# A change to a kernel

A Trainium2 kernel in raw Bass. Each change is traced through the code before it is run; then its result is given, and at the end why.

## The inputs

From the reference program:

~~~python
D_MODEL = 1024
BATCH = 1
SEQ = 256
DEPTH = 2
HEAD_DIM = 64
BLOCK = 128
SB_HEADS = 4
SB_WIDTH = SB_HEADS * HEAD_DIM
RW_HEADS = 4
RW_WIDTH = RW_HEADS * HEAD_DIM
DECAY_LORA = 64
AAA_LORA = 64
GATE_LORA = 160
RW_GN_EPS = 64e-5
SW_HEADS = 8
SW_KV_HEADS = 2
SW_WIDTH = SW_HEADS * HEAD_DIM
SW_KV_WIDTH = SW_KV_HEADS * HEAD_DIM
WINDOW = 128
MIX_WIDTH = SB_WIDTH + RW_WIDTH + SW_WIDTH
RW_IN_SIZES = (RW_WIDTH, RW_WIDTH, RW_WIDTH, DECAY_LORA, AAA_LORA, GATE_LORA)
RW_IN_WIDTH = 3 * RW_WIDTH + DECAY_LORA + AAA_LORA + GATE_LORA
IN_SIZES = (SB_WIDTH, SB_WIDTH, SB_WIDTH, RW_IN_WIDTH, SW_WIDTH, SW_KV_WIDTH, SW_KV_WIDTH)
IN_WIDTH = 3 * SB_WIDTH + RW_IN_WIDTH + SW_WIDTH + 2 * SW_KV_WIDTH
D_FF = 2816
NORM_EPS = 1e-6
kernel_name = "hybrid_sb_rwkv7_swa_macaron"
_drawn_inputs = setup_inputs
def setup_inputs(seed: int = 0) -> dict:
    key = jax.random.key(seed)
    ks = iter(jax.random.split(key, 32))
    nrm = lambda shape, s: jax.random.normal(next(ks), shape, jnp.float32) * s
    L, D = DEPTH, D_MODEL
    gain = lambda shape: 1.0 + nrm(shape, 0.05)
    return {
        "x": jax.random.normal(next(ks), (BATCH, SEQ, D), jnp.float32),
        "ffn1_norm": gain((L, D)),
        "ffn1_w_in": nrm((L, D, 2 * D_FF), D ** -0.5),
        "ffn1_w_out": nrm((L, D_FF, D), D_FF ** -0.5),
        "mix_norm": gain((L, D)),
        "mix_w_in": nrm((L, D, IN_WIDTH), D ** -0.5),
        "mix_w_out": nrm((L, MIX_WIDTH, D), MIX_WIDTH ** -0.5),
        "rw_mu": jax.random.uniform(next(ks), (L, RW_IN_WIDTH), jnp.float32),
        "rw_w0": nrm((L, RW_WIDTH), 0.5),
        "rw_w_up": nrm((L, DECAY_LORA, RW_WIDTH), 0.5 * DECAY_LORA ** -0.5),
        "rw_a0": nrm((L, RW_WIDTH), 0.5),
        "rw_a_up": nrm((L, AAA_LORA, RW_WIDTH), 0.5 * AAA_LORA ** -0.5),
        "rw_g_up": nrm((L, GATE_LORA, RW_WIDTH), GATE_LORA ** -0.5),
        "rw_k_k": 0.85 + nrm((L, RW_WIDTH), 0.05),
        "rw_k_a": 1.0 + nrm((L, RW_WIDTH), 0.05),
        "rw_r_k": nrm((L, RW_HEADS, HEAD_DIM), 0.1),
        "rw_gn_g": gain((L, RW_WIDTH)),
        "rw_gn_b": nrm((L, RW_WIDTH), 0.02),
        "sw_sinks": nrm((L, SW_HEADS), 0.5),
        "ffn2_norm": gain((L, D)),
        "ffn2_w_in": nrm((L, D, 2 * D_FF), D ** -0.5),
        "ffn2_w_out": nrm((L, D_FF, D), D_FF ** -0.5),
        "final_norm": gain((D,)),
    }
def setup_inputs(seed=0):
    import zlib
    import numpy as np
    out = dict(_drawn_inputs(seed))
    spreads = {}
    factors = {'rw_k_k': 8.0, 'rw_k_a': 2.7, 'rw_gn_g': 2.948, 'rw_gn_b': 8.0, 'sw_sinks': 2.701}
    for name, (base, spread) in spreads.items():
        noise = np.random.default_rng([zlib.crc32(name.encode()), seed]).standard_normal(out[name].shape)
        drawn = base * np.exp(spread * noise) if base else spread * noise
        out[name] = __import__('jax').numpy.asarray(drawn.astype(out[name].dtype))
    for name, factor in factors.items():
        out[name] = (out[name] * factor).astype(out[name].dtype)
    return out
~~~

## The kernel

This version passes the check below. Parts that the changes do not touch are left out, as marked.

~~~python
from contextlib import ExitStack
import concourse.bass as bass
from concourse import mybir
ALU = mybir.AluOpType
ACT = mybir.ActivationFunctionType
AX_X = mybir.AxisListType.X
F32 = mybir.dt.float32
F32R = mybir.dt.float32r
BF16 = mybir.dt.bfloat16
P = 128
BANK = 512
NORM_EPS = 1e-6
GN_EPS = 64e-5
WINDOW = 128
HD = 64
# ... lines 16 to 20 left out
):
    _, T, D = x.shape
    DEPTH, F, _ = ffn1_w_out.shape
    TT = T // P
    KT = D // P
    GW = 2 * P
    NG = F // GW
    C = rw_w0.shape[1]
    CT = C // P
    NH = C // HD
    SB = NH * HD
    LORA = rw_w_up.shape[1]
    GATE = rw_g_up.shape[1]
    GH = GATE // 2
# ... lines 35 to 37 left out
    SCALE = HD ** -0.5
    E05 = 0.6065306597126334
    assert T == 2 * P and F % GW == 0 and CT == 2 and NH == 4 and LORA == 64
    RW0 = 3 * SB
    SW0 = RW0 + 3 * C + 2 * LORA + GATE
    IN_COLS = [
        (RW0 + 3 * C, 2 * LORA + GATE),
# ... lines 45 to 51 stand in the diff
    NIN = len(IN_COLS)
# ... lines 53 to 61 stand in the diff
        def sb(name, shape, dt=F32):
            return ctx.enter_context(nc.sbuf_tensor(name, shape, dt))
        class Signal:
            def __init__(self, name, per_layer, before=0, step=1):
                self.sem = ctx.enter_context(nc.semaphore(name))
# ... lines 67 to 79 left out
        x_sb = sb("x_sb", [P, TT, D])
        xs = sb("xs", [P, TT, D])
        gain = sb("gain", [P, D])
        ssq = sb("ssq", [P, TT])
        meansq = sb("meansq", [P, TT])
        rstd = sb("rstd", [P, TT])
# ... lines 86 to 88 left out
        act_hi = sb("act_hi", [P, KT, T], F32R)
        act_lo = sb("act_lo", [P, KT, T], F32R)
        raw = [sb(f"raw{s}", [P, PIECE[s]]) for s in range(SLOTS)]
        w_hi = [sb(f"w_hi{s}", [P, PIECE[s]], F32R) for s in range(SLOTS)]
        w_lo = [sb(f"w_lo{s}", [P, PIECE[s]], F32R) for s in range(SLOTS)]
        silu = sb("silu", [P, 2 * T])
# ... lines 95 to 100 stand in the diff
        head_ones = sb("head_ones", [P, P])
        head_of = sb("head_of", [P, 2])
        before = sb("before", [P, 3 * P], BF16)
# ... lines 104 to 110 left out
        p_mug = sb("p_mug", [GH, 2])
# ... lines 112 to 144 left out
        vx = sb("vx", [P, CT, T])
# ... lines 146 to 174 left out
        sbq = sb("sbq", [P, CT, T])
        sbk = view(vx[:].rearrange("p c t -> p (c t)"), 0, CT, T)
        sbv = view(low, 4 * T, TT, SB)
        xs_flat = xs[:].rearrange("p t d -> p (t d)")
# ... lines 179 to 186 left out
        sw_neg = sb("sw_neg", [P, 2, SWH])
        sw_es = sb("sw_es", [P, 2, SWH])
# ... lines 189 to 195 stand in the diff
        slots_free = ctx.enter_context(nc.semaphore("slots_free"))
        x_loaded = ctx.enter_context(nc.semaphore("x_loaded"))
        stored = ctx.enter_context(nc.semaphore("stored"))
        loaded = [Signal(f"loaded{s}", USES[s], step=16) for s in range(SLOTS)]
        hi_ready = [Signal(f"hi_ready{s}", USES[s]) for s in range(SLOTS)]
        split_ready = [Signal(f"split_ready{s}", USES[s], before=1) for s in range(SLOTS)]
        used = [Signal(f"used{s}", USES[s], before=1) for s in range(SLOTS)]
# ... lines 203 to 206 left out
        x_ready = Signal("x_ready", NORMS * TT, before=TT)
        ssq_ready = Signal("ssq_ready", NORMS * TT)
        rstd_ready = Signal("rstd_ready", NORMS * TT)
        xs_ready = Signal("xs_ready", NORMS * TT, before=1)
        xt_ready = Signal("xt_ready", NORMS * 4)
        act_hi_ready = Signal("act_hi_ready", NORMS * 4)
        act_ready = Signal("act_ready", NORMS * 4)
        silu_ready = Signal("silu_ready", 2 * NG)
        hid_ready = Signal("hid_ready", 2 * NG)
        hid_hi_ready = Signal("hid_hi_ready", 2 * NG)
        hid_split = Signal("hid_split", 2 * NG)
        y_ready = Signal("y_ready", NORMS)
# ... lines 219 to 221 left out
        proj_out = Signal("proj_out", NIN)
        gate_out = Signal("gate_out", 1)
        zeroed = Signal("zeroed", 6)
        shifted = Signal("shifted", 5)
# ... lines 226 to 284 left out
        pair_split = Signal("pair_split", TILE_PAIRS)
        rwt_out = Signal("rwt_out", TT)
# ... lines 287 to 295 stand in the diff
            return t[:].rearrange("p a b -> p (a b)")
        block = ctx.enter_context(nc.Block())
        @block.sync
        def _(sp):
            def gain_load(layer, norm, w):
                sp.wait_ge(slots_free, 1)
                sp.wait_ge(*xs_ready(layer, norm * TT))
# ... lines 303 to 311 stand in the diff
                col = slot * F + i * GW
                load(layer, slot, ffn_use(ffn, slot, i), block3(raw[slot], KT, GW),
# ... lines 314 to 320 stand in the diff
                load_in(layer, ffn, w_in, 0, 1)
                load_in(layer, ffn, w_in, 1, 1)
                load_down(layer, ffn, w_out, 0)
                with sp.Fori(1, NG - 1) as i:
                    load_in(layer, ffn, w_in, 0, i + 1)
                    load_in(layer, ffn, w_in, 1, i + 1)
                    load_down(layer, ffn, w_out, i)
                load_down(layer, ffn, w_out, NG - 1)
            def param_loads(layer):
                def par(dst, src):
                    sp.dma_start(dst, src).then_inc(params.sem, 16)
                rkv = slice(0, 3 * C)
                wa = slice(3 * C, 3 * C + 2 * LORA)
# ... lines 334 to 344 left out
                par(g_up[:], rw_g_up.rearrange("l (j p) c -> l p j c", p=GH)[layer, :, :, :])
# ... lines 346 to 348 left out
            def mixer_loads(layer):
                w_in = mix_w_in.rearrange("l (k p) c -> l p k c", p=P)
                w_out = mix_w_out.rearrange("l (k p) c -> l p k c", p=P)
                for m in range(NMIX):
# ... lines 353 to 359 stand in the diff
            with sp.Fori(0, DEPTH) as layer:
                gain_load(layer, 0, row(ffn1_norm, layer))
                ffn_loads(layer, 0, ffn1_w_in, ffn1_w_out)
                gain_load(layer, 1, row(mix_norm, layer))
                param_loads(layer)
                mixer_loads(layer)
# ... lines 366 to 374 stand in the diff
            def const(instruction):
                n_const[0] += 1
# ... lines 377 to 380 left out
            def rstd_of(layer, norm, chained_at=None):
                for t in range(TT):
                    pool.wait_ge(*ssq_ready(layer, norm * TT + t + 1))
                    ms = meansq[:, t:t + 1]
                    pool_chain.link(pool, layer if chained_at is None else chained_at,
                                    pool.tensor_tensor(ms, ssq[:, t:t + 1], eps[:, 0:1], ALU.add))
                    pool.tensor_tensor(rstd[:, t:t + 1], ms, minus_half[:, 0:1], ALU.pow) \
                        .then_inc(rstd_ready.sem, 1)
# ... lines 389 to 413 left out
            for i, n in enumerate(LEVELS):
                first = level_mask[:, i, :].rearrange("p (b r u) -> p b r u", r=2, u=n)[:, :, 0, :]
# ... lines 416 to 428 left out
            pool.memset(gn_eps[:], GN_EPS).then_inc(consts_ready, 1)
            pool.wait_ge(consts_ready, 1)
            def mixer(layer):
# ... lines 432 to 453 left out
                pool.tensor_tensor(
# ... lines 455 to 457 left out
                    ALU.mult).then_inc(bonus_v_ready.sem, 1)
# ... lines 459 to 464 left out
            with pool.Fori(0, DEPTH) as layer:
# ... lines 466 to 471 left out
        def _(act):
            def hi(layer, slot, use, n):
                act.wait_ge(*loaded[slot](layer, use + 1))
                act.wait_ge(*used[slot](layer, use))
# ... lines 476 to 494 stand in the diff
                    n = ffn * NG + i
                    act.wait_ge(*used[0](layer, ffn_use(ffn, 0, i) + 1))
# ... lines 497 to 517 stand in the diff
            def mixer(layer):
                def project_out(m, dst, src, scale=1.0):
                    piece_out(layer, m)
                    act.activation(dst, src, ACT.Copy, scale=scale).then_inc(proj_out.sem, 1)
                    if m + SLOTS < NMIX:
                        mix_hi(layer, m + SLOTS)
                def two(b):
                    return bank[b][:].rearrange("p (c t) -> p c t", c=2)
                piece_out(layer, 0)
                act.copy(gate_p[:, :, 1:], bank[2][0:GH, :].rearrange("p (c t) -> p c t", c=2)) \
                    .then_inc(gate_out.sem, 1)
                project_out(0, lora_p[:, 1:], bank[0][:, 0:T])
                project_out(1, k_p[:, :, 1:], two(1))
# ... lines 531 to 533 left out
                act.activation(sig_g[:], xg[:], ACT.Tanh, scale=0.5).then_inc(sig_ready.sem, 1)
                project_out(2, r_p[:, :, 1:], two(0))
                act.wait_ge(*params_pool(layer, 2))
                for n, s in ((0, sig_w), (1, sig_a)):
                    act.wait_ge(*lora_out(layer, n + 1))
                    for c in range(CT):
                        ins = act.activation(s[:, c, :], bank[3 + n][:, c * T:(c + 1) * T], ACT.Tanh,
                                             bias=p_half[:, n, c:c + 1], scale=0.5)
                    ins.then_inc(sig_ready.sem, 1)
# ... lines 543 to 554 stand in the diff
                act.wait_ge(*g_out(layer, 1))
                act.copy(g_tok[:], two(2)).then_inc(g_ready.sem, 1)
                project_out(7, swq[:, 0:2, :], two(1), SCALE)
                project_out(8, swq[:, 2:4, :], two(0), SCALE)
                piece_out(layer, 9)
                act_chain.link(act, layer, act.copy(swk[:, 0, :], bank[1][:, 0:T]))
                for half in range(2):
                    act.dma_start(swk[half * HD:(half + 1) * HD, 1, :],
                                  swk[(1 - half) * HD:(2 - half) * HD, 0, :]).then_inc(swk_swapped.sem, 16)
                project_out(9, swv[:], bank[1][:, T:].rearrange("p (c t) -> p c t", c=TT))
                act.wait_ge(*bk_out(layer, 1))
                act.copy(bk_tok[:], two(3)).then_inc(bk_ready.sem, 1)
# ... lines 567 to 582 left out
                def tiles_hi(pair, k0, n_out, signal):
                    act.wait_ge(*signal(layer, n_out))
                    act.copy(act_hi[:, k0:k0 + 2, :], two(0)).then_inc(pair_hi.sem, 1)
# ... lines 586 to 593 left out
                def sw_turn(h):
# ... lines 595 to 598 left out
                    act.copy(sw_pt[:, i, :], bank[6 + i][:, 0:3 * P]).then_inc(swt_ready.sem, 1)
                for slot in range(NSLOT):
                    for what, h in SLOT[slot]:
                        if what == "sbz":
                            sb_log(h)
                        elif what == "sbi":
                            sb_exp(h)
                        elif what == "sbout":
                            tiles_hi(0, 0, NH, sbo_out)
                        elif what == "swmax":
                            sw_sink()
                        elif what == "swe":
                            sw_exp(h)
                        elif what == "swt":
                            sw_turn(h)
# ... lines 614 to 619 stand in the diff
                sa_out_(0)
                sa_out_(1)
                for q in range(TT):
                    act.wait_ge(*rwt_out(layer, q + 1))
                    act.copy(act_hi[:, 2:4, q * P:(q + 1) * P],
                             bank[6 + q][:, 0:2 * P].rearrange("p (c t) -> p c t", c=CT)) \
                        .then_inc(rwt_hi.sem, 1)
# ... lines 627 to 641 stand in the diff
            def lo(layer, slot, use, n):
                dve.wait_ge(*hi_ready[slot](layer, use + 1))
                dve.tensor_tensor(w_lo[slot][:, 0:n], raw[slot][:, 0:n],
                                  w_hi[slot][:, 0:n].bitcast(F32), ALU.subtract) \
# ... lines 646 to 678 stand in the diff
                    dve.wait_ge(*silu_ready(layer, n + 1))
                    dve.wait_ge(*used[1](layer, ffn_use(ffn, 1, i) + 1))
                    if not isinstance(i, int) or i > 0:
                        dve.wait_ge(*hid_split(layer, n))
# ... lines 683 to 712 stand in the diff
                def shift(n, dst, src, mu):
                    dve.wait_ge(*shifted(layer, n))
                    for c, m in enumerate(mu):
                        at = (slice(None), c) if len(mu) > 1 else (slice(None),)
                        cur = src[:, c, 1:] if len(mu) > 1 else src[:, 1:]
                        ins = dve.scalar_tensor_tensor(dst[at], dst[at], m, cur, ALU.mult, ALU.add)
# ... lines 719 to 730 left out
                dve.tensor_tensor(kk_sq[:], kkr[:], kkr[:], ALU.mult).then_inc(kk_sq_ready.sem, 1)
# ... lines 732 to 773 left out
                dve.tensor_tensor(km[:], chunks(kd), neg[:], ALU.mult).then_inc(chan_ready.sem, 1)
# ... lines 775 to 797 left out
                for q in range(TT):
# ... lines 799 to 801 left out
                    dve.tensor_tensor(inv_t[:, mat4(q), :], over4(ident[:]), inv_t[:, mat4(q), :],
                                      ALU.subtract).then_inc(inv_ready.sem, 1)
# ... lines 804 to 821 left out
                def sw_bias(h):
                    slope = 2.0 ** (-8.0 * (h + 1) / SWH)
                    dve.wait_ge(*swz_out(layer, h + 1))
                    dve.scalar_tensor_tensor(sw_p[:, h, :], dist[:], -slope, bank[6 + h % NZ][:, 0:3 * P],
                                             ALU.mult, ALU.add).then_inc(swz_ready.sem, 1)
# ... lines 827 to 831 left out
                def sw_maxima():
# ... lines 833 to 836 left out
                    dve.tensor_tensor(sw_es[:], sinks[:].unsqueeze(1).to_broadcast([P, 2, SWH]), sw_max[:],
                                      ALU.subtract).then_inc(sw_max_ready.sem, 1)
                def sw_norm(half):
                    hs = slice(4 * half, 4 * half + 4)
                    dve.wait_ge(*swe_ready(layer, 4 * half + 4))
# ... lines 842 to 849 left out
                for slot in range(NSLOT):
                    lev, phase = slot // 2 + 1, slot % 2
                    for q in range(TT):
# ... lines 853 to 860 left out
                        else:
# ... lines 862 to 865 left out
                            dve.tensor_tensor(inv_t[:, mat4(q), :], inv_t[:, mat4(q), :],
                                              four(bank[2 + q]), ALU.subtract).then_inc(inv_ready.sem, 1)
# ... lines 868 to 900 left out
                def gate_heads(q):
# ... lines 902 to 908 left out
                    dve.tensor_tensor(y_c[:, q, :], y_c[:, q, :], g_tok[:, q, :], ALU.mult) \
# ... lines 910 to 913 left out
                for h in range(NH):
                    c, ch = h // 2, slice(HD * (h % 2), HD * (h % 2) + HD)
                    ins = dve.tensor_scalar(s0[ch, c, h % 2, :],
                                            bank[1][ch, BANK - C + c * HD:BANK - C + (c + 1) * HD],
                                            hop_decay[ch, c:c + 1], None, ALU.mult)
                ins.then_inc(s0_ready.sem, 1)
                group_norm(0)
# ... lines 921 to 926 stand in the diff
                    dve.wait_ge(*rwt_hi(layer, q + 1))
                    dst = (slice(None), slice(2, 4), slice(q * P, (q + 1) * P))
                    dve.tensor_tensor(act_lo[dst], bank[6 + q][:, 0:2 * P].rearrange("p (c t) -> p c t", c=CT),
                                      act_hi[dst].bitcast(F32), ALU.subtract).then_inc(rwt_split.sem, 1)
            for s in range(SLOTS):
                dve.engine_nop().then_inc(split_ready[s].sem, 1)
                dve.engine_nop().then_inc(used[s].sem, 1)
            dve.engine_nop().then_inc(xs_ready.sem, 1)
            dve.engine_nop().then_inc(slots_free, 1)
# ... lines 936 to 949 stand in the diff
                    .then_inc(params_pool.sem, 1)
# ... lines 951 to 961 stand in the diff
                w, a = [t[w_at] for t in w_parts], [t[x_at] for t in x_parts]
                for n, (i, j) in enumerate(((0, 0), (0, 1), (1, 0))):
                    lhs, rhs_ = (w[i], a[j]) if w_stationary else (a[i], w[j])
                    ins = pe.matmul(out_, lhs, rhs_, start=first and n == 0, stop=last and n == 2)
                return ins
            def weights(slot, n, width):
# ... lines 968 to 1028 stand in the diff
                    pe.wait_ge(*split_ready[slot](layer, use + 1))
# ... lines 1030 to 1048 stand in the diff
                    for c in range(CT):
                        ins = pe.matmul(bank[3 + n][:, c * T:(c + 1) * T], wa_up[w, c * P:(c + 1) * P], r,
                                        start=True, stop=True)
                    ins.then_inc(lora_out.sem, 1)
                two_tiles(3)
# ... lines 1054 to 1056 left out
                two_tiles(4)
# ... lines 1058 to 1070 left out
                slot, done, b = piece(6)
                for t in range(TT):
                    ins = token_major(slot, 256, 0, SB, t, b[:, t * SB:(t + 1) * SB])
                ins.then_inc(done, 1)
# ... lines 1075 to 1087 left out
                slot, done, b = piece(9)
# ... lines 1089 to 1091 left out
                ins.then_inc(done, 1)
# ... lines 1093 to 1204 left out
                def project_back(m, t):
                    slot, use = mix_use(m)
                    k0 = OUT_KT[m - NIN]
                    if t == 0:
                        pe.wait_ge(*split_ready[slot](layer, use + 1))
                    for half in range(2):
                        for j in range(2):
                            ins = parts(Y_B[2 * t + half][:], weights(slot, 2, D), act_parts,
                                        (ALL, j, slice(half * BANK, (half + 1) * BANK)),
                                        (ALL, k0 + j, slice(t * P, (t + 1) * P)),
                                        m == NIN and j == 0, m == NMIX - 1 and j == 1, False)
                    if t == 0:
                        if m == NMIX - 1:
                            ins.then_inc(y_ready.sem, 1)
                    else:
                        ins.then_inc(used[slot].sem, 1)
# ... lines 1221 to 1274 left out
                project_back(10, 0)
                solve(0)
                project_back(10, 1)
                next_state()
                read_out(0)
                project_back(11, 0)
                solve_rhs(1)
                project_back(11, 1)
                solve(1)
# ... lines 1284 to 1299 stand in the diff
    [("sbz", 0), ("sbz", 1)],
    [("sbi", 0), ("sbi", 1)],
# ... lines 1302 to 1332 left out
~~~

## The check

Each version is built for the chip and then run in the instruction-level simulator with its race detector on. The run must end, and the outputs must be finite and agree with the reference within bounds. A version can fail by a data race, a semaphore race, a deadlock, NaN or inf, wrong values, a read of memory that it has not written, or a refusal by the build. The simulator fills memory that was never written with NaN and refuses most reads of bytes that still belong to an earlier tile.

## Change 1, to the kernel above

~~~diff
--- before.py
+++ after.py
@@ -45,7 +45,7 @@
         (RW0 + C, C),
         (RW0, C),
         (RW0 + 2 * C, C),
-        (0, SB), (SB, SB), (2 * SB, SB),
+        (SB, SB), (0, SB), (2 * SB, SB),
         (SW0, 256), (SW0 + 256, 256),
         (SW0 + 512, 256),
     ]
@@ -53,9 +53,11 @@
     OUT_KT = [0, 4, 6, 2]
     NMIX = NIN + len(OUT_KT)
     SLOTS = 3
-    MIX_USES = [len(range(s, NMIX, SLOTS)) for s in range(SLOTS)]
-    USES = [2 * NG + m for m in MIX_USES]
-    PIECE = [KT * max(n for _, n in IN_COLS[s::SLOTS]) for s in range(SLOTS)]
+    FFN_USES = [NG + 1, NG, NG - 1]
+    MIX_SLOT = [(m + 1) % SLOTS for m in range(NMIX)]
+    MIX_USES = [MIX_SLOT.count(s) for s in range(SLOTS)]
+    USES = [2 * f + m for f, m in zip(FFN_USES, MIX_USES)]
+    PIECE = [KT * max([n for (_, n), at in zip(IN_COLS, MIX_SLOT) if at == s]) for s in range(SLOTS)]
     NORMS = 3
     ctx = ExitStack()
     with ctx:
@@ -95,6 +97,7 @@
         hid = sb("hid", [P, 2 * T])
         hid_hi = sb("hid_hi", [P, 2, T], F32R)
         hid_lo = sb("hid_lo", [P, 2, T], F32R)
+        last_hi, last_lo = [t[:, 0:2 * TT, P:] for t in (act_hi, act_lo)]
         ident = sb("ident", [P, P])
         ones = sb("ones", [P, P])
         suffix = sb("suffix", [P, P])
@@ -189,7 +192,7 @@
         sw_den = sb("sw_den", [P, 2, SWH])
         bank = [ctx.enter_context(nc.psum_tensor(f"bank{i}", [P, BANK], F32)) for i in range(8)]
         GATE_B, UP_B, Y_B = bank[0], bank[1], bank[2:6]
-        TR_B = [bank[6], bank[7], bank[0], bank[1]]
+        TR_B = bank[6:8]
         consts = ctx.enter_context(nc.semaphore("consts"))
         ident_ready = ctx.enter_context(nc.semaphore("ident_ready"))
         consts_ready = ctx.enter_context(nc.semaphore("consts_ready"))
@@ -287,9 +290,14 @@
         rwt_hi = Signal("rwt_hi", TT)
         rwt_split = Signal("rwt_split", TT)
         def mix_use(m):
-            return m % SLOTS, NG + m // SLOTS
+            slot = MIX_SLOT[m]
+            return slot, FFN_USES[slot] + MIX_SLOT[:m].count(slot)
         def ffn_use(ffn, slot, i):
-            return (0 if ffn == 0 else NG + MIX_USES[slot]) + i
+            return (0 if ffn == 0 else FFN_USES[slot] + MIX_USES[slot]) + i
+        def down_slot(i):
+            return (0, NG) if isinstance(i, int) and i == NG - 1 else (2, i)
+        def ffn_order(ffn):
+            return (1, 0) if ffn == 0 else (0, 1)
         def block3(t, n, width):
             return t[:, 0:n * width].rearrange("p (k c) -> p k c", k=n)
         def wide(t):
@@ -303,9 +311,13 @@
                 sp.dma_start(gain[:], w.to_broadcast([P, D])).then_inc(gain_loaded.sem, 16)
             def row(w, layer):
                 return w[bass.ds(layer, 1), :]
-            def load(layer, slot, use, dst, src):
+            def raw_free(layer, *pieces):
                 sp.wait_ge(slots_free, 1)
-                sp.wait_ge(*split_ready[slot](layer, use))
+                for wait in [split_ready[slot](layer, use) for slot, use in pieces]:
+                    sp.wait_ge(*wait)
+            def load(layer, slot, use, dst, src, free=False):
+                if not free:
+                    raw_free(layer, (slot, use))
                 sp.dma_start(dst, src).then_inc(loaded[slot].sem, 16)
             def load_in(layer, ffn, w, slot, i):
                 src = w.rearrange("l (k p) c -> l p k c", p=P)
@@ -314,7 +326,8 @@
                      src[layer, :, :, bass.ds(col, GW)])
             def load_down(layer, ffn, w, i):
                 src = w.rearrange("l (g k p) c -> l p g k c", k=2, p=P)
-                load(layer, 2, ffn_use(ffn, 2, i), block3(raw[2], 2, D), src[layer, :, i, :, :])
+                slot, use = down_slot(i)
+                load(layer, slot, ffn_use(ffn, slot, use), block3(raw[slot], 2, D), src[layer, :, i, :, :])
             def ffn_loads(layer, ffn, w_in, w_out):
                 load_in(layer, ffn, w_in, 0, 0)
                 load_in(layer, ffn, w_in, 1, 0)
@@ -353,7 +366,10 @@
                     slot, use = mix_use(m)
                     if m < NIN:
                         c0, n = IN_COLS[m]
-                        load(layer, slot, use, block3(raw[slot], KT, n), w_in[layer, :, :, c0:c0 + n])
+                        if IN_COLS[m + 1:m + 2] == [(0, SB)]:
+                            raw_free(layer, mix_use(m), mix_use(m + 1))
+                        load(layer, slot, use, block3(raw[slot], KT, n),
+                             w_in[layer, :, :, c0:c0 + n], free=(0, SB) in IN_COLS[m:m + 2])
                     else:
                         kt = OUT_KT[m - NIN]
                         load(layer, slot, use, block3(raw[slot], 2, D), w_out[layer, :, kt:kt + 2, :])
@@ -366,9 +382,10 @@
                 gain_load(layer, 2, row(ffn2_norm, layer))
                 ffn_loads(layer, 1, ffn2_w_in, ffn2_w_out)
             gain_load(DEPTH, 0, final_norm.rearrange("(a d) -> a d", a=1))
-            sp.wait_ge(*xs_ready(DEPTH, TT))
-            sp.dma_start(out.rearrange("b (t p) d -> p (b t) d", p=P), xs[:]).then_inc(stored, 16)
-            sp.wait_ge(stored, 16)
+            for t in range(TT):
+                sp.wait_ge(*xs_ready(DEPTH, t + 1))
+                sp.dma_start(out[0, t * P:(t + 1) * P, :], xs[:, t, :]).then_inc(stored, 16)
+            sp.wait_ge(stored, 16 * TT)
         @block.gpsimd
         def _(pool):
             n_const = [0]
@@ -476,19 +493,20 @@
                 act.copy(w_hi[slot][:, 0:n], raw[slot][:, 0:n]).then_inc(hi_ready[slot].sem, 1)
             def ffn_hi(layer, ffn, slot, i):
                 hi(layer, slot, ffn_use(ffn, slot, i), KT * GW)
+            def down_hi(layer, ffn, i):
+                slot, use = down_slot(i)
+                ffn_hi(layer, ffn, slot, use)
             def mix_hi(layer, m):
                 slot, use = mix_use(m)
                 hi(layer, slot, use, KT * IN_COLS[m][1] if m < NIN else 2 * D)
-            def norm_squares(layer, norm):
-                for t in range(TT):
-                    act.wait_ge(*x_ready(layer, (norm - 1) * TT + t + 1))
-                    act.activation(xs[:, t, :], x_sb[:, t, :], ACT.Square, scale=D ** -0.5,
-                                   accum_out=ssq[:, t:t + 1]).then_inc(ssq_ready.sem, 1)
-            def norm_hi(layer, norm):
-                for b in range(4):
-                    t, k0 = b // 2, 4 * (b % 2)
-                    act.wait_ge(*xt_ready(layer, norm * 4 + b + 1))
-                    act.copy(act_hi[:, k0:k0 + 4, t * P:(t + 1) * P],
+            def norm_squares(layer, norm, t):
+                act.wait_ge(*x_ready(layer, (norm - 1) * TT + t + 1))
+                act.activation(xs[:, t, :], x_sb[:, t, :], ACT.Square, scale=D ** -0.5,
+                               accum_out=ssq[:, t:t + 1]).then_inc(ssq_ready.sem, 1)
+            def norm_hi(layer, norm, t):
+                for b in range(2):
+                    act.wait_ge(*xt_ready(layer, norm * 4 + 2 * t + b + 1))
+                    act.copy(act_hi[:, 4 * b:4 * b + 4, t * P:(t + 1) * P],
                              TR_B[b][:].rearrange("p (k t) -> p k t", k=4)).then_inc(act_hi_ready.sem, 1)
             def ffn(layer, ffn):
                 def gate(i):
@@ -497,21 +515,17 @@
                     if not isinstance(i, int) or i > 0:
                         act.wait_ge(*hid_ready(layer, n))
                     act.activation(silu[:], GATE_B[:], ACT.Silu).then_inc(silu_ready.sem, 1)
-                ffn_hi(layer, ffn, 0, 0)
-                norm_squares(layer, 2 * ffn)
-                ffn_hi(layer, ffn, 1, 0)
-                norm_hi(layer, 2 * ffn)
                 gate(0)
                 ffn_hi(layer, ffn, 0, 1)
                 ffn_hi(layer, ffn, 1, 1)
                 with act.Fori(1, NG - 1) as i:
-                    ffn_hi(layer, ffn, 2, i - 1)
+                    down_hi(layer, ffn, i - 1)
                     gate(i)
                     ffn_hi(layer, ffn, 0, i + 1)
                     ffn_hi(layer, ffn, 1, i + 1)
-                ffn_hi(layer, ffn, 2, NG - 2)
+                down_hi(layer, ffn, NG - 2)
                 gate(NG - 1)
-                ffn_hi(layer, ffn, 2, NG - 1)
+                down_hi(layer, ffn, NG - 1)
             def piece_out(layer, m):
                 slot, use = mix_use(m)
                 act.wait_ge(*used[slot](layer, use + 1))
@@ -543,12 +557,12 @@
                 project_out(3, v_p[:, :, 1:], two(1))
                 act.wait_ge(*kk_max(layer, 1))
                 act.activation(kk_norm[:], kk_norm[:], ACT.Sqrt).then_inc(kk_sqrt.sem, 1)
-                project_out(4, sbq[:], two(0), SCALE)
+                project_out(4, sbk[:], two(0))
                 act.wait_ge(*cum_ready(layer, 2))
                 act.activation(pos[:], cumc[:], ACT.Exp, scale=-1.0).then_inc(decay_ready.sem, 1)
                 act.activation(neg[:], cumc[:, :, 1:], ACT.Exp).then_inc(decay_ready.sem, 1)
                 act.activation(hop_decay[:], hop[:], ACT.Exp, scale=-1.0).then_inc(decay_ready.sem, 1)
-                project_out(5, sbk[:], two(1))
+                project_out(5, sbq[:], two(1), SCALE)
                 act.wait_ge(*v_out(layer, 1))
                 act.copy(v_tok[:], two(5)).then_inc(v_ready.sem, 1)
                 project_out(6, sbv[:], two(0))
@@ -614,6 +628,7 @@
                         elif what == "swout":
                             tiles_hi(1 + h, 4 + 2 * h, 4 * (h + 1), swo_out)
                 mix_hi(layer, 13)
+                ffn_hi(layer, 1, ffn_order(1)[0], 0)
                 def sa_out_(q):
                     act.wait_ge(*sa_out(layer, q + 1))
                     act.copy(sa[:, q, :], bank[7][:, 0:C]).then_inc(sa_ready.sem, 1)
@@ -627,15 +642,29 @@
             for t in range(TT):
                 act.dma_start(x_sb[:, t, :], x[0, t * P:(t + 1) * P, :]).then_inc(x_loaded, 16)
             with act.Fori(0, DEPTH) as layer:
+                ffn_hi(layer, 0, ffn_order(0)[0], 0)
+                norm_squares(layer, 0, 0)
+                norm_hi(layer, 0, 0)
+                norm_squares(layer, 0, 1)
+                ffn_hi(layer, 0, ffn_order(0)[1], 0)
+                norm_hi(layer, 0, 1)
                 ffn(layer, 0)
                 mix_hi(layer, 0)
+                norm_squares(layer, 1, 0)
                 mix_hi(layer, 1)
-                norm_squares(layer, 1)
+                norm_hi(layer, 1, 0)
+                norm_squares(layer, 1, 1)
+                norm_hi(layer, 1, 1)
                 mix_hi(layer, 2)
-                norm_hi(layer, 1)
                 mixer(layer)
+                norm_squares(layer, 2, 0)
+                ffn_hi(layer, 1, ffn_order(1)[1], 0)
+                norm_hi(layer, 2, 0)
+                norm_squares(layer, 2, 1)
+                norm_hi(layer, 2, 1)
                 ffn(layer, 1)
-            norm_squares(DEPTH, 0)
+            for t in range(TT):
+                norm_squares(DEPTH, 0, t)
             act_chain.ended()
         @block.vector
         def _(dve):
@@ -646,33 +675,35 @@
                     .then_inc(split_ready[slot].sem, 1)
             def ffn_lo(layer, ffn, slot, i):
                 lo(layer, slot, ffn_use(ffn, slot, i), KT * GW)
+            def down_lo(layer, ffn, i):
+                slot, use = down_slot(i)
+                ffn_lo(layer, ffn, slot, use)
             def mix_lo(layer, m):
                 slot, use = mix_use(m)
                 lo(layer, slot, use, KT * IN_COLS[m][1] if m < NIN else 2 * D)
-            def norm_scale(layer, norm):
+            def norm_scale(layer, norm, t):
                 dve.wait_ge(*gain_loaded(layer, norm + 1))
-                for t in range(TT):
-                    dve.wait_ge(*rstd_ready(layer, norm * TT + t + 1))
-                    dve.scalar_tensor_tensor(xs[:, t, :], x_sb[:, t, :], rstd[:, t:t + 1], gain[:],
-                                             ALU.mult, ALU.mult).then_inc(xs_ready.sem, 1)
-            def norm_lo(layer, norm):
-                for b in range(4):
-                    t, k0 = b // 2, 4 * (b % 2)
-                    dst = (slice(None), slice(k0, k0 + 4), slice(t * P, (t + 1) * P))
-                    dve.wait_ge(*act_hi_ready(layer, norm * 4 + b + 1))
+                dve.wait_ge(*rstd_ready(layer, norm * TT + t + 1))
+                dve.scalar_tensor_tensor(xs[:, t, :], x_sb[:, t, :], rstd[:, t:t + 1], gain[:],
+                                         ALU.mult, ALU.mult).then_inc(xs_ready.sem, 1)
+            def norm_lo(layer, norm, t):
+                for b in range(2):
+                    dst = (slice(None), slice(4 * b, 4 * b + 4), slice(t * P, (t + 1) * P))
+                    dve.wait_ge(*act_hi_ready(layer, norm * 4 + 2 * t + b + 1))
                     dve.tensor_tensor(act_lo[dst], TR_B[b][:].rearrange("p (k t) -> p k t", k=4),
                                       act_hi[dst].bitcast(F32), ALU.subtract).then_inc(act_ready.sem, 1)
-            def residual(layer, norm, scale, last_slot, last_use):
-                for t in range(TT):
-                    if t == 0:
-                        dve.wait_ge(*y_ready(layer, norm + 1))
-                    else:
-                        dve.wait_ge(*used[last_slot](layer, last_use + 1))
-                    for half in range(2):
-                        cols = slice(half * BANK, (half + 1) * BANK)
-                        ins = dve.scalar_tensor_tensor(x_sb[:, t, cols], Y_B[2 * t + half][:], scale,
-                                                       x_sb[:, t, cols], ALU.mult, ALU.add)
-                    ins.then_inc(x_ready.sem, 1)
+            def residual(layer, norm, t):
+                if t == 0:
+                    dve.wait_ge(*y_ready(layer, norm + 1))
+                else:
+                    slot, use = mix_use(NMIX - 1) if norm == 1 else (0, ffn_use(norm // 2, 0, NG))
+                    dve.wait_ge(*used[slot](layer, use + 1))
+                for half in range(2):
+                    cols = slice(half * BANK, (half + 1) * BANK)
+                    ins = dve.scalar_tensor_tensor(x_sb[:, t, cols], Y_B[2 * t + half][:],
+                                                   1.0 if norm == 1 else 0.5, x_sb[:, t, cols],
+                                                   ALU.mult, ALU.add)
+                ins.then_inc(x_ready.sem, 1)
             def ffn(layer, ffn):
                 def hidden(i):
                     n = ffn * NG + i
@@ -683,30 +714,30 @@
                     dve.tensor_tensor(hid[:], UP_B[:], silu[:], ALU.mult).then_inc(hid_ready.sem, 1)
                 def hidden_split(i):
                     n = ffn * NG + i
+                    own = isinstance(i, int) and i == NG - 1
+                    h, l = (last_hi, last_lo) if own else (hid_hi[:], hid_lo[:])
+                    whole = hid[:].rearrange("p (a b) -> p a b", a=2 * TT if own else 2)
                     dve.wait_ge(*hid_ready(layer, n + 1))
-                    dve.wait_ge(*used[2](layer, ffn_use(ffn, 2, i)))
-                    dve.tensor_copy(wide(hid_hi), hid[:]).then_inc(hid_hi_ready.sem, 1)
+                    if not own:
+                        dve.wait_ge(*used[2](layer, ffn_use(ffn, 2, i)))
+                    dve.tensor_copy(h, whole).then_inc(hid_hi_ready.sem, 1)
                     dve.wait_ge(*hid_hi_ready(layer, n + 1))
-                    dve.tensor_tensor(wide(hid_lo), hid[:], wide(hid_hi).bitcast(F32), ALU.subtract) \
+                    dve.tensor_tensor(l, whole, h.bitcast(F32), ALU.subtract) \
                         .then_inc(hid_split.sem, 1)
-                ffn_lo(layer, ffn, 0, 0)
-                norm_scale(layer, 2 * ffn)
-                ffn_lo(layer, ffn, 1, 0)
-                norm_lo(layer, 2 * ffn)
                 ffn_lo(layer, ffn, 0, 1)
                 hidden(0)
                 ffn_lo(layer, ffn, 1, 1)
                 with dve.Fori(1, NG - 1) as i:
                     hidden_split(i - 1)
-                    ffn_lo(layer, ffn, 2, i - 1)
+                    down_lo(layer, ffn, i - 1)
                     ffn_lo(layer, ffn, 0, i + 1)
                     hidden(i)
                     ffn_lo(layer, ffn, 1, i + 1)
                 hidden_split(NG - 2)
-                ffn_lo(layer, ffn, 2, NG - 2)
+                down_lo(layer, ffn, NG - 2)
                 hidden(NG - 1)
-                ffn_lo(layer, ffn, 2, NG - 1)
                 hidden_split(NG - 1)
+                down_lo(layer, ffn, NG - 1)
             def mixer(layer):
                 def link(ins):
                     dve_chain.link(dve, layer, ins)
@@ -921,6 +952,7 @@
                 negate_rhs(1)
                 gate_heads(0)
                 mix_lo(layer, 13)
+                ffn_lo(layer, 1, ffn_order(1)[0], 0)
                 group_norm(1)
                 gate_heads(1)
                 for q in range(TT):
@@ -936,14 +968,23 @@
             dve.wait_ge(x_loaded, 16 * TT)
             for _ in range(TT):
                 dve.engine_nop().then_inc(x_ready.sem, 1)
+            norm_scale(0, 0, 0)
             with dve.Fori(0, DEPTH) as layer:
+                norm_lo(layer, 0, 0)
+                ffn_lo(layer, 0, ffn_order(0)[0], 0)
+                norm_scale(layer, 0, 1)
+                ffn_lo(layer, 0, ffn_order(0)[1], 0)
+                norm_lo(layer, 0, 1)
                 ffn(layer, 0)
                 mix_lo(layer, 0)
+                residual(layer, 0, 0)
+                norm_scale(layer, 1, 0)
+                residual(layer, 0, 1)
+                norm_lo(layer, 1, 0)
                 mix_lo(layer, 1)
-                residual(layer, 0, 0.5, 2, ffn_use(0, 2, NG - 1))
-                norm_scale(layer, 1)
+                norm_scale(layer, 1, 1)
+                norm_lo(layer, 1, 1)
                 mix_lo(layer, 2)
-                norm_lo(layer, 1)
                 dve.wait_ge(*params(layer, NPAR))
                 dve.tensor_scalar(p_half[:], p_vec[:, 0:2, :], 0.5, None, ALU.mult).then_inc(params_pool.sem, 1)
                 dve.tensor_scalar(p_1mka[:], p_vec[:, 3, :], -1.0, 1.0, ALU.mult, ALU.add) \
@@ -951,11 +992,19 @@
                 dve.wait_ge(*params_pool(layer, 2))
                 dve.wait_ge(consts_ready, 1)
                 mixer(layer)
-                residual(layer, 1, 1.0, *mix_use(NMIX - 1))
+                residual(layer, 1, 0)
+                norm_scale(layer, 2, 0)
+                residual(layer, 1, 1)
+                norm_lo(layer, 2, 0)
+                ffn_lo(layer, 1, ffn_order(1)[1], 0)
+                norm_scale(layer, 2, 1)
+                norm_lo(layer, 2, 1)
                 ffn(layer, 1)
-                residual(layer, 2, 0.5, 2, ffn_use(1, 2, NG - 1))
+                residual(layer, 2, 0)
+                norm_scale(layer + 1, 0, 0)
+                residual(layer, 2, 1)
             dve_chain.ended()
-            norm_scale(DEPTH, 0)
+            norm_scale(DEPTH, 0, 1)
         @block.tensor
         def _(pe):
             def parts(out_, w_parts, x_parts, w_at, x_at, first, last, w_stationary):
@@ -968,61 +1017,80 @@
                 return [block3(t[slot], n, width) for t in (w_hi, w_lo)]
             act_parts = [act_hi[:], act_lo[:]]
             ALL = slice(None)
-            def feature_major(slot, width, col, m, out_):
+            def feature_major(slot, width, col, m, out_, tokens=ALL):
                 for k in range(KT):
-                    ins = parts(out_, weights(slot, KT, width), act_parts, (ALL, k, slice(col, col + m)),
-                                (ALL, k, ALL), k == 0, k == KT - 1, True)
+                    ins = parts(out_[:, tokens], weights(slot, KT, width), act_parts,
+                                (ALL, k, slice(col, col + m)), (ALL, k, tokens), k == 0, k == KT - 1, True)
                 return ins
+            def tile_of(t):
+                return slice(t * P, (t + 1) * P)
             def token_major(slot, width, col, n, t, out_):
                 for k in range(KT):
                     ins = parts(out_, weights(slot, KT, width), act_parts, (ALL, k, slice(col, col + n)),
                                 (ALL, k, slice(t * P, (t + 1) * P)), k == 0, k == KT - 1, False)
                 return ins
-            def norm_turn(layer, norm):
-                for b in range(4):
-                    t, k0 = b // 2, 4 * (b % 2)
-                    if b % 2 == 0:
-                        pe.wait_ge(*xs_ready(layer, norm * TT + t + 1))
+            def norm_turn(layer, norm, t):
+                pe.wait_ge(*xs_ready(layer, norm * TT + t + 1))
+                for b in range(2):
                     for k in range(4):
                         ins = pe.transpose(TR_B[b][:, k * P:(k + 1) * P],
-                                           xs[:, t, (k0 + k) * P:(k0 + k + 1) * P], ident[:])
+                                           xs[:, t, (4 * b + k) * P:(4 * b + k + 1) * P], ident[:])
                     ins.then_inc(xt_ready.sem, 1)
-                pe.wait_ge(*act_ready(layer, norm * 4 + 4))
+            def turned(layer, norm, t):
+                pe.wait_ge(*act_ready(layer, norm * 4 + 2 * t + 2))
+            def first_products(layer, norm, one, two):
+                norm_turn(layer, norm, 0)
+                turned(layer, norm, 0)
+                one(0)
+                norm_turn(layer, norm, 1)
+                two(0)
+                turned(layer, norm, 1)
+                one(1)
+                two(1)
             def ffn(layer, ffn):
-                def product(slot, i, out_):
+                def product(slot, i, tokens=ALL, last=True):
                     pe.wait_ge(*split_ready[slot](layer, ffn_use(ffn, slot, i) + 1))
+                    out_ = (GATE_B, UP_B)[slot]
                     for j in range(2):
-                        ins = feature_major(slot, GW, j * P, P, out_[:, j * T:(j + 1) * T])
-                    ins.then_inc(used[slot].sem, 1)
-                def up_and_gate(i, first=False):
+                        ins = feature_major(slot, GW, j * P, P, out_[:, j * T:(j + 1) * T], tokens)
+                    if last:
+                        ins.then_inc(used[slot].sem, 1)
+                def up_and_gate(i):
                     n = ffn * NG + i
-                    if not first:
-                        pe.wait_ge(*silu_ready(layer, n))
-                    product(0, i, GATE_B)
-                    if not first:
-                        pe.wait_ge(*hid_ready(layer, n))
-                    product(1, i, UP_B)
-                def down(i, first=False, last=False):
-                    pe.wait_ge(*hid_split(layer, ffn * NG + i + 1))
-                    pe.wait_ge(*split_ready[2](layer, ffn_use(ffn, 2, i) + 1))
+                    pe.wait_ge(*silu_ready(layer, n))
+                    product(0, i)
+                    pe.wait_ge(*hid_ready(layer, n))
+                    product(1, i)
+                def down(i, t, first=False, last=False):
+                    slot, use = down_slot(i)
+                    if t == 0:
+                        pe.wait_ge(*hid_split(layer, ffn * NG + i + 1))
+                        pe.wait_ge(*split_ready[slot](layer, ffn_use(ffn, slot, use) + 1))
+                    for half in range(2):
+                        for j in range(2):
+                            ins = parts(Y_B[2 * t + half][:], weights(slot, 2, D),
+                                        [last_hi, last_lo] if last else [hid_hi[:], hid_lo[:]],
+                                        (ALL, j, slice(half * BANK, (half + 1) * BANK)),
+                                        (ALL, TT * j + t, ALL) if last else (ALL, j, tile_of(t)),
+                                        first and j == 0, last and j == 1, False)
+                    if t == TT - 1:
+                        ins.then_inc(used[slot].sem, 1)
+                    elif last:
+                        ins.then_inc(y_ready.sem, 1)
+                one, two = [lambda t, slot=slot: product(slot, 0, tile_of(t), t == TT - 1)
+                            for slot in ffn_order(ffn)]
+                first_products(layer, 2 * ffn, one, two)
+                up_and_gate(1)
+                for t in range(TT):
+                    down(0, t, first=True)
+                with pe.Fori(2, NG - 1) as i:
+                    up_and_gate(i)
                     for t in range(TT):
-                        for half in range(2):
-                            for j in range(2):
-                                ins = parts(Y_B[2 * t + half][:], weights(2, 2, D), [hid_hi[:], hid_lo[:]],
-                                            (ALL, j, slice(half * BANK, (half + 1) * BANK)),
-                                            (ALL, j, slice(t * P, (t + 1) * P)),
-                                            first and j == 0, last and j == 1, False)
-                            if last and half == 1 and t < TT - 1:
-                                ins.then_inc(y_ready.sem, 1)
-                    ins.then_inc(used[2].sem, 1)
-                norm_turn(layer, 2 * ffn)
-                up_and_gate(0, first=True)
-                up_and_gate(1)
-                down(0, first=True)
-                with pe.Fori(2, NG) as i:
-                    up_and_gate(i)
-                    down(i - 1)
-                down(NG - 1, last=True)
+                        down(i - 1, t)
+                up_and_gate(NG - 1)
+                for t in range(TT):
+                    down(NG - 2, t)
+                    down(NG - 1, t, last=True)
             def mixer(layer):
                 def piece(m):
                     slot, use = mix_use(m)
@@ -1030,19 +1098,24 @@
                     if m >= 2 and m < NIN:
                         pe.wait_ge(*proj_out(layer, m - 1))
                     return slot, used[slot].sem, bank[m % 2]
-                def two_tiles(m):
+                def two_tiles(m, tokens=ALL, last=True):
                     slot, done, b = piece(m)
                     for j in range(2):
-                        ins = feature_major(slot, 256, j * P, P, b[:, j * T:(j + 1) * T])
-                    ins.then_inc(done, 1)
-                slot, done, b = piece(0)
-                width = IN_COLS[0][1]
-                feature_major(slot, width, 0, P, b[:, 0:T])
-                for j in range(2):
-                    ins = feature_major(slot, width, P + j * GH, GH, bank[2][0:GH, j * T:(j + 1) * T])
-                ins.then_inc(done, 1)
-                two_tiles(1)
+                        ins = feature_major(slot, 256, j * P, P, b[:, j * T:(j + 1) * T], tokens)
+                    if last:
+                        ins.then_inc(done, 1)
+                def low_rank(t):
+                    slot, done, b = piece(0)
+                    width = IN_COLS[0][1]
+                    feature_major(slot, width, 0, P, b[:, 0:T], tile_of(t))
+                    for j in range(2):
+                        ins = feature_major(slot, width, P + j * GH, GH, bank[2][0:GH, j * T:(j + 1) * T],
+                                            tile_of(t))
+                    if t == TT - 1:
+                        ins.then_inc(done, 1)
+                first_products(layer, 1, low_rank, lambda t: two_tiles(1, tile_of(t), t == TT - 1))
                 two_tiles(2)
+                pe.wait_ge(consts_ready, 1)
                 pe.wait_ge(*params(layer, NPAR))
                 pe.wait_ge(*tw_ready(layer, 1))
                 for n, (w, r) in enumerate(((slice(0, LORA), tw[:]), (slice(LORA, P), xwa[LORA:P, :]))):
@@ -1284,16 +1357,15 @@
                 project_back(12, 0)
                 read_out(1)
                 turn_heads(0)
+                pe.wait_ge(*rwt_split(layer, 1))
+                project_back(13, 0)
                 project_back(12, 1)
                 turn_heads(1)
-                for q in range(TT):
-                    pe.wait_ge(*rwt_split(layer, q + 1))
-                    project_back(13, q)
+                pe.wait_ge(*rwt_split(layer, 2))
+                project_back(13, 1)
             pe.wait_ge(ident_ready, 1)
             with pe.Fori(0, DEPTH) as layer:
                 ffn(layer, 0)
-                norm_turn(layer, 1)
-                pe.wait_ge(consts_ready, 1)
                 mixer(layer)
                 ffn(layer, 1)
 SLOT = [
~~~

### Trace

1. Hunks in order.
 - IN_COLS swaps the sb q and k columns: m=4 is now (SB,SB), m=5 is (0,SB).
 - Slot tables: FFN_USES [NG+1, NG, NG-1], MIX_SLOT (m+1)%3, new USES and PIECE.
 - last_hi/last_lo are views of act_hi/act_lo [:, 0:4, 128:256].
 - TR_B shrinks to banks 6 and 7.
 - mix_use and ffn_use are changed; down_slot and ffn_order are new.
 - SP: raw_free, paired wait before m=4, down_slot in load_down, per-tile store.
 - ACT: per-tile squares and hi, an early ffn2 split, sbk/sbq swap.
 - DVE: per-tile scale, lo and residual; own hidden_split.
 - PE: per-tile norm_turn, first_products, last two downs merged, project_back(13,0) earlier.

2. Slot counts. F=2816, GW=256, so NG=11. NMIX=14. MIX_SLOT = 1,2,0,1,2,0,1,2,0,1,2,0,1,2, so MIX_USES = [4,5,5]. FFN uses: slot 0 takes gates 0..10 plus the last down at index 11, which is 12; slot 1 takes 11; slot 2 takes downs 0..9, which is 10. USES = [28,27,25]. The mixer starts at 12, 11, 10 and ffn 1 at 16, 16, 15. These agree.

3. PIECE. m=0 has width 2*64+160=288 and slot 1, so PIECE[1]=8*288=2304; the others are 2048. Before, slot 0 held 2304. A down piece is 2*1024=2048 and fits slot 0. The total is unchanged, so space is not affected; last_hi and last_lo are views.

4. Load order on SP against slot use. ffn: gate0, up0, gate1, up1, down0, then i in 1..9: gate i+1, up i+1, down i; finally down 10 into slot 0 use 11. Slot 0's use order is gate 10 (use 10), then down 10 (use 11). That load waits split_ready[0](10+1), the DVE split of gate 10. Inside Fori i is not an int, and covers 1..9, so down_slot gives slot 2. In ACT's loop down_hi(i-1) covers 0..8, then down_hi(NG-2)=9 in slot 2, then 10 in slot 0. This closes.

5. raw_free and m=4. IN_COLS[5:6]==[(0,SB)] holds at m=4, so waits precede for mix_use(4)=(2,11) and mix_use(5)=(0,13). split_ready[2] 11 means m=1 split; split_ready[0] 13 means m=2 split. Neither depends on m=4, so no cycle. Both loads then go with free=True. sbk is a view of vx, not raw; raw only needs its own slot free. m=4 waits a little longer only. Closed.

6. sbk moved earlier. sbk is a view of vx, and is now written by project_out(4), before it was project_out(5). Who reads vx? v shift writes vx from v_p after project_out(3); then the PE v transposes read it (v_out, to bank 5, as act.copy(v_tok, two(5)) waits v_out). In the passing code the write of sbk in project_out(5) came after waits on piece 5 and cum_ready(2), while v_out is waited only after it. So vx's readers must be ordered before the ACT write by something. project_out(4) waits only used[slot] for piece 4, plus the earlier waits kk_max(1). The piece 4 `used` increment comes from PE's two_tiles(4); between two_tiles(3) and two_tiles(4) lines 1054 to 1056 stand, and lines 1058 to 1070 stand between two_tiles(4) and piece(6), with two_tiles(5) among them.

7. Is vx complete by piece 4's output? m=3 is v: `project_out(3, v_p[:, :, 1:], two(1))` runs on ACT. Then DVE shifts v_p into vx and PE transposes vx into bank 5. For PE to have transposed vx before completing two_tiles(4), the transposes would need to sit in the three lines 1054 to 1056, between the two calls. Lines 1054 to 1056 likely concern the kk head sums (kk_sq_ready, whose result feeds kk_max), since ACT waits kk_max after project_out(3), and PE must produce those first. Three lines cannot be read here, but the v transposes need PE to wait on the v shift, and v_out is waited by ACT after project_out(5).

8. Is there perhaps an ordering for the previous position? project_out(5) follows `act.wait_ge(*cum_ready(layer, 2))`. In the passing code two_tiles(5)'s `used` may come after PE's v transposes in lines 1058 to 1070, and cum_ready may bring Pool. With the move, the write of sbk would lose those orders.

9. But the wait in SP may be the intended replacement. It is not: SP's waits concern only raw. The order of the vx readers against project_out(4) rests on lines that are left out, so this stays an open risk, not a finding.

10. Norm transposes with two banks. norm_turn(0) fills banks 6 and 7; `turned(layer, norm, 0)` waits act_ready 2, which DVE raises after ACT's copy and its own subtraction. norm_turn(1) follows that wait, so the banks are free. one(0) reads only tokens 0..127. Each product group runs start to stop before the next one in its bank, so a later start clears no open partial sum.

11. low_rank writes bank 2 (Y_B[0]). DVE runs residual(0,0), which reads banks 2 and 3, before norm_scale(1,0), and PE waits on that xs_ready. Banks 3 and 4 come later, after xs_ready of tile 1, which follows residual(0,1). Closed.

12. last_hi overwrites act tokens 128..255, k 0..3. The writer, hidden_split(10), waits hid_ready 11, which needs up 10 finished on PE: `hidden` waits used[1]. Gate 10 ended earlier in PE order. The readers are done.

13. gain. norm_scale(layer+1,0,0) waits gain_loaded, whose load waits xs_ready for all six scales of the layer; norm_scale(2,1) precedes it on DVE. Closed. The store counts 16*TT, consistent.

14. Is the early `ffn_hi(layer, 1, ffn_order(1)[0], 0)` on ACT satisfiable where it stands? ffn_order(1)[0] is 0, ffn_use(1,0,0)=16. hi waits `used[0](layer, 16)`: sixteen finished uses of slot 0, twelve from ffn 0 and four from the mixer, m=2, 5, 8, 11. The sixteenth is m=11, raised by the last matmul of project_back(11, 1), under `ins.then_inc(used[slot].sem, 1)`.

15. PE order: project_back(10,0), solve(0), project_back(10,1), next_state(), read_out(0), project_back(11,0), solve_rhs(1), project_back(11,1), solve(1). ACT order: mix_hi(13), ffn_hi, sa_out_(0), sa_out_(1). mix_hi(13) is slot 2, use 14, and needs m=10, which PE finishes before next_state; that one passes. ffn_hi then holds ACT until project_back(11,1).

16. Must PE have sa before that point? sa[:, 0, :] is the solve's result, copied by ACT from bank 7 with sa_ready. PE reads only SBUF operands, so bank 7 cannot be used directly. next_state forms the state that DVE turns into s0 from bank 1, and read_out(0) gives chunk 0's output; both need chunk 0's solved rows. The bodies are in lines left out, but a state and read-out that ignore sa would not be the recurrence, and both calls stand after solve(0) and before project_back(11,0).

17. So ACT waits in ffn_hi for m=11; PE waits for sa_ready ahead of m=11; sa_ready comes from ACT's next instruction after ffn_hi. ACT issues in order, so the copy cannot pass the wait. DVE's ffn_lo stands after mix_lo(13) and only waits on ACT's hi_ready, so it supplies nothing. The cycle arises in layer 0 on every schedule.

18. project_back(13,0) before turn_heads(1): it needs rwt_split 1, which DVE raises after gate_heads(1) and ACT's tile 0 copy, neither needing turn_heads(1). No second cycle there.

19. Weighing: the vx reuse is a possible race, undecided by the printed lines. The ACT and PE cycle of steps 14 to 17 is certain given that next_state or read_out(0) reads sa. The forecast is that the run stops in the first layer's mixer, with ACT held on used[0] and PE on sa_ready.

Verdict before the run: it deadlocks (chance of passing: 7 in 100).

### Result

The version failed with a data race.

~~~text
RaceCondition: Single-core race (core 0)
WRITE(vx) without proper synchronization with prior op WRITE(vx) which is Pool instruction #78, but this WRITE is only synchronized with Pool instructions through #77.
Prior Instruction I-618 :  PL TensorTensor wait:S[proj_out]>=R[Pool_tmp_615] out=[dt.float32@vx_set:[[512, 128], [1, 512]]] in=[dt.float32@early_set+1799:[[3072, 128], [257, 2], [1, 256]], dt.float32@early_set+1800:[[3072, 128], [257, 2], [1, 256]]] op=AluOpType.subtract  update:S[shifted]++1
Current Instruction I-940 : ACT Activation wait:S[used2]>=R[Activation_tmp_937] out=[dt.float32@vx_set:[[512, 128], [1, 512]]] in=[dt.float32@bank0_set:[[512, 128], [1, 512]], 0, 1, 0] func=ActivationFunctionType.Copy  update:S[proj_out]++1
~~~

## Trying a fix

ACT I-940 overwrites all of vx after waiting on used2. Piece 4 uses slot 2, and `project_out(4, sbk[:], two(0))` writes sbk, a view of vx. Pool I-618, #78, writes vx and raises shifted; ACT is ordered only through #77. Steps 6 to 9 left this reuse undecided. The IN_COLS swap moves the write ahead of ACT's wait for piece 5 and `cum_ready(layer, 2)`. A repair that keeps sbk a view of vx must put the write behind every use of vx. A `v_out` wait would cover the transposes, but other readers may stand in left-out lines. Restoring this q/k order returns the write to its passing position. Separately, steps 14 to 17 find a deadlock: `ffn_hi` must follow the sa copies.

~~~diff
--- before.py
+++ after.py
@@ -46,5 +46,5 @@
         (RW0, C),
         (RW0 + 2 * C, C),
-        (SB, SB), (0, SB), (2 * SB, SB),
+        (0, SB), (SB, SB), (2 * SB, SB),
         (SW0, 256), (SW0 + 256, 256),
         (SW0 + 512, 256),
@@ -558,10 +558,10 @@
                 act.wait_ge(*kk_max(layer, 1))
                 act.activation(kk_norm[:], kk_norm[:], ACT.Sqrt).then_inc(kk_sqrt.sem, 1)
-                project_out(4, sbk[:], two(0))
+                project_out(4, sbq[:], two(0), SCALE)
                 act.wait_ge(*cum_ready(layer, 2))
                 act.activation(pos[:], cumc[:], ACT.Exp, scale=-1.0).then_inc(decay_ready.sem, 1)
                 act.activation(neg[:], cumc[:, :, 1:], ACT.Exp).then_inc(decay_ready.sem, 1)
                 act.activation(hop_decay[:], hop[:], ACT.Exp, scale=-1.0).then_inc(decay_ready.sem, 1)
-                project_out(5, sbq[:], two(1), SCALE)
+                project_out(5, sbk[:], two(1))
                 act.wait_ge(*v_out(layer, 1))
                 act.copy(v_tok[:], two(5)).then_inc(v_ready.sem, 1)
@@ -629,5 +629,4 @@
                             tiles_hi(1 + h, 4 + 2 * h, 4 * (h + 1), swo_out)
                 mix_hi(layer, 13)
-                ffn_hi(layer, 1, ffn_order(1)[0], 0)
                 def sa_out_(q):
                     act.wait_ge(*sa_out(layer, q + 1))
@@ -635,4 +634,5 @@
                 sa_out_(0)
                 sa_out_(1)
+                ffn_hi(layer, 1, ffn_order(1)[0], 0)
                 for q in range(TT):
                     act.wait_ge(*rwt_out(layer, q + 1))
~~~

The vx write regains its earlier waits. The paired SP wait moves to m=3 and asks for the splits of m=0 and m=1, both already loaded, so it closes. After both sa copies, `ffn_hi` waits for m=11, which PE finishes before `solve(1)`; DVE's `ffn_lo` follows `negate_rhs(1)`, so no cycle is added. Semaphore counts and space are unchanged. The remaining risk is a fault in left-out lines that the race hid, such as another alias. Chance of passing: 80 in 100.

The patched version passed the check.

With the q/k order restored, the race detector found no unordered use of `vx`. The waits that give this order stand partly in left-out lines, and the patched version was not run on a chip. It cures the race and gives up the k-before-q order; the paired load wait now falls at m=3. The `ffn_hi` move was not tested alone: "find a deadlock" is likely, since the bodies of `next_state` and `read_out` are left out. It gives up splitting ffn2's first piece before the `sa` copies.

## Why change 1 failed

A write must be ordered after every earlier access to its bytes by another engine, through one wait or several together; the Trainium skill's architecture overview says that engines run independently and need a semaphore. Before the change, `act.wait_ge(*cum_ready(layer, 2))` and the wait for piece 5 preceded the `sbk` write, and the wait for piece 5 likely carried that order. A chip is exposed too, since ACT's k values and Pool's v values can overwrite each other (not run).

The trace in hindsight. Steps 6 to 9 reached the right buffer and call, then stopped at "this stays an open risk, not a finding". They named DVE's shift into `vx`, but then asked only whether the readers of `vx` were ordered. Step 7 misses Pool's subtraction into `vx`. The printed code already points to the gap: `piece(m)` waits `proj_out(layer, m - 1)`, so that wait in piece 4 does not require v's output, and the other wait left just before the write is `kk_max`, on the k path by its name. Lines left out could still have ordered the write; the message says that they do not. Step 8's suggestion that `cum_ready` may bring Pool was a guess.

Step 19 misranked the two. It calls the cycle "certain given that next_state or read_out(0) reads sa", and its forecast, like step 17's "on every schedule", drops that condition. `project_out(4)` also runs long before `mix_hi(layer, 13)`, so a race there is met first. That deadlock remains likely but not shown: the patched version moves `ffn_hi` behind both `sa` copies, and no run had the race cured with the call in its old place.

To carry over. When a write into a buffer that shares bytes with another is moved earlier, list the waits left before it and check that together they cover every earlier writer and reader of those bytes on other engines. A wait on another piece's product does so only where that product is itself ordered after those accesses.
